# A change to a kernel

A Trainium2 kernel in Tile. Each change is traced through the code before it is run; then its result is given, and at the end why.

## The inputs

From the reference program:

~~~python
D_MODEL = 1024
BATCH = 1
SEQ = 1024
DEPTH = 2
N_MIXERS = 2
N_MLA = (DEPTH + 1) // 2
N_SSM = DEPTH // 2
MLA_HEADS = 8
QK_NOPE = 128
QK_ROPE = 64
V_DIM = 128
Q_LORA = 256
KV_LORA = 128
ROPE_THETA = 10000.0
Q_BLOCK = 128
SSM_WIDTH = D_MODEL
GROUP_CH = 16
N_GROUPS = SSM_WIDTH // GROUP_CH
STATE = 64
DT_MIN = 0.001
DT_MAX = 0.1
D_FF = 4 * D_MODEL
ALPHA = (2 * DEPTH) ** 0.25
BETA = (8 * DEPTH) ** -0.25
LN_EPS = 1e-5
RMS_EPS = 1e-6
kernel_name = "hybrid_mla_s5_deepnorm_adaln"
~~~

The reference program's inputs, by name, type and shape:

~~~text
x: float32 [1, 1024, 1024]
c: float32 [1, 1024]
positions: int32 [1, 1024]
mla_w_in: float32 [1, 1024, 448]
mla_q_norm: float32 [1, 256]
mla_w_qb: float32 [1, 256, 1536]
mla_kv_norm: float32 [1, 128]
mla_w_kvb: float32 [1, 128, 2048]
mla_w_o: float32 [1, 1024, 1024]
ssm_w_in: float32 [1, 1024, 1024]
ssm_log_dt: float32 [1, 64]
ssm_a_re: float32 [1, 64, 64]
ssm_a_im: float32 [1, 64, 64]
ssm_b_re: float32 [1, 64, 64, 16]
ssm_b_im: float32 [1, 64, 64, 16]
ssm_c_re: float32 [1, 64, 16, 64]
ssm_c_im: float32 [1, 64, 16, 64]
ssm_d: float32 [1, 1024]
ssm_w_glu: float32 [1, 1024, 1024]
ssm_b_glu: float32 [1, 1024]
ssm_w_out: float32 [1, 1024, 1024]
mlp_w1: float32 [2, 1024, 4096]
mlp_b1: float32 [2, 4096]
mlp_w2: float32 [2, 4096, 1024]
mlp_b2: float32 [2, 1024]
mod_mix_w: float32 [2, 1024, 3072]
mod_mix_b: float32 [2, 3072]
mod_ffn_w: float32 [2, 1024, 3072]
mod_ffn_b: float32 [2, 3072]
ln_mix_g: float32 [2, 1024]
ln_mix_b: float32 [2, 1024]
ln_ffn_g: float32 [2, 1024]
ln_ffn_b: float32 [2, 1024]
~~~

## The kernel

This version passes the check below. Parts that the changes do not touch are left out, as marked.

~~~python
import math
from contextlib import ExitStack
import concourse.bass as bass
import concourse.tile as tile
from concourse import mybir
from concourse._compat import with_exitstack
from concourse.masks import make_identity
F32 = mybir.dt.float32
F32R = mybir.dt.float32r
I32 = mybir.dt.int32
AF = mybir.ActivationFunctionType
ALU = mybir.AluOpType
# ... lines 13 to 25 left out
ALPHA = 4.0 ** 0.25
# ... lines 27 to 33 left out
def kernel_body(
# ... lines 35 to 39 left out
    ssm_c_re, ssm_c_im, ssm_d, ssm_w_glu, ssm_b_glu, ssm_w_out,
    mlp_w1, mlp_b1, mlp_w2, mlp_b2,
    mod_mix_w, mod_mix_b, mod_ffn_w, mod_ffn_b,
    ln_mix_g, ln_mix_b, ln_ffn_g, ln_ffn_b,
    out,
    dbg=None,
):
    nc = tc.nc
    V, S, P, PE, SY = nc.vector, nc.scalar, nc.gpsimd, nc.tensor, nc.sync
    PSUM = bass.MemoryType.PSUM
    DRAM = bass.MemoryType.DRAM
    def pool(name, bufs=1, side="left", space=None):
# ... lines 52 to 56 left out
        return tc.alloc_tile_pool(**kw)
    def tap(name, ap):
        if dbg is not None and name in dbg:
            SY.dma_start(dbg[name], ap)
    def f32(ap):
# ... lines 62 to 68 stand in the diff
        PE.matmul(ps, ll, rh, start=False, stop=stop)
    cst = pool("cst")
    ident = cst.tile([128, 128], F32, name="ident")
    make_identity(nc, ident)
    ones = cst.tile([128, 128], F32, name="ones")
    P.memset(ones, 1.0)
    cmask = cst.tile([128, 128], F32, name="cmask")
    P.memset(cmask, 0.0)
    P.affine_select(out=cmask, in_=cmask, pattern=[[-1, 128]], compare_op=ALU.is_ge,
                    fill=NEG, base=0, channel_multiplier=1)
    vt1 = cst.tile([128, 128], F32, name="vt1")
# ... lines 80 to 88 left out
    P.memset(sgn[0:64], -1.0)
    P.memset(sgn[64:128], 1.0)
    P.memset(nsgn[0:64], 1.0)
    P.memset(nsgn[64:128], -1.0)
    drm = pool("drm", space=DRAM)
    def vmodb(i, m):
        return vt1[:, i * 24 + m * 8: i * 24 + m * 8 + 8]
    VC = 96
# ... lines 97 to 115 stand in the diff
        vyy()
        V.scalar_tensor_tensor(tmp, tmp, -40.0 / 3.0, tmp, ALU.add, ALU.mult)
        V.tensor_scalar(tmp, tmp, 80.0, -3.0 / 256.0, ALU.add, ALU.mult)
        V.tensor_tensor(y, y, tmp, ALU.mult)
    def rnd(dst, src, mul):
        V.tensor_scalar(dst, src, mul, MAGIC, ALU.mult, ALU.add)
        V.tensor_scalar(dst, dst, MAGIC, None, ALU.subtract)
    def vexp(wp, dst, src, n, pre):
# ... lines 124 to 127 left out
        V.tensor_scalar(xx, src, 88.72, -87.33, ALU.min, ALU.max)
# ... lines 129 to 138 left out
        V.tensor_scalar(kk, src, -87.33, None, ALU.is_gt)
        V.tensor_tensor(dst, dst, kk, ALU.mult)
    def sincos(wp, co, si, th, n, pre, pool_eng=False):
# ... lines 142 to 147 left out
        E = P if pool_eng else V
        w = wp.tile([128, n], F32, name=pre + "w") if pool_eng else None
        def ts(out, a, c1, c2):
            E.tensor_scalar(out, a, c1, c2, ALU.mult, ALU.add)
        def mul_add(out, a, c1, b):
            if pool_eng:
                ts(w, a, c1, 0.0)
                E.tensor_tensor(out, w, b, ALU.add)
            else:
                E.scalar_tensor_tensor(out, a, c1, b, ALU.mult, ALU.add)
        def add_mul(out, a, c1, b):
            if pool_eng:
                ts(w, a, 1.0, c1)
                E.tensor_tensor(out, w, b, ALU.mult)
            else:
                E.scalar_tensor_tensor(out, a, c1, b, ALU.add, ALU.mult)
        def rnd_(out, a, c1):
            ts(out, a, c1, MAGIC)
            ts(out, out, 1.0, -MAGIC)
# ... lines 167 to 172 left out
        E.tensor_tensor(z, r, r, ALU.mult)
        ts(s, z, -1.9515295891e-4, 8.3321608736e-3)
        E.tensor_tensor(s, s, z, ALU.mult)
        add_mul(s, s, -1.6666654611e-1, z)
        add_mul(s, s, 1.0, r)
        ts(r, z, 2.443315711809948e-5, -1.388731625493765e-3)
        E.tensor_tensor(r, r, z, ALU.mult)
        add_mul(r, r, 4.166664568298827e-2, z)
        add_mul(r, r, -0.5, z)
        ts(r, r, 1.0, 1.0)
        if pool_eng:
            E.tensor_tensor(z, m, m, ALU.mult)
            ts(w, z, -1.0, 7.0)
            E.tensor_tensor(k, w, z, ALU.mult)
            ts(k, k, 1.0 / 6.0, 0.0)
        else:
            E.scalar_tensor_tensor(k, m, -1.0, m, ALU.mult, ALU.max)
        ts(q, k, -1.0, 1.0)
        ts(k, k, -1.0, 2.0)
        E.tensor_tensor(m, m, k, ALU.mult)
        E.tensor_tensor(co, r, q, ALU.mult)
        E.tensor_tensor(k, s, m, ALU.mult)
        E.tensor_tensor(co, co, k, ALU.subtract)
        E.tensor_tensor(si, s, q, ALU.mult)
        E.tensor_tensor(k, r, m, ALU.mult)
        E.tensor_tensor(si, si, k, ALU.add)
# ... lines 199 to 221 left out
    def load_mod(m, half, part):
# ... lines 223 to 225 left out
        if (m, half) == (1, 0):
            cs_ = slice(part * 256, part * 256 + 256)
            SY.dma_start(w[:, :, cs_], mix0[:, :, m, cs_])
        else:
            ks = slice(part * 4, part * 4 + 4)
# ... lines 231 to 254 left out
    ps = tr4()
# ... lines 256 to 267 left out
    def xT_of(t):
        hi = hp_.tile([128, 8, 128], F32R, tag="xh", name="xh", bufs=5)
        lo = hp_.tile([128, 8, 128], F32R, tag="xl", name="xl", bufs=5)
# ... lines 271 to 278 left out
    def mod_cols(m, half, cols):
# ... lines 280 to 283 left out
        sl = slice(128 * cols[0], 128 * cols[0] + n)
# ... lines 285 to 298 left out
    def scaled(k):
        hi, lo = (hp_.tile([128, 448], F32R, tag=g, name=g, bufs=8) for g in ("wh", "wl"))
        wk.append((hi, lo))
        S.activation(hi, wraw[k], AF.Copy, scale=sc1[:, 1, k:k + 1])
# ... lines 303 to 338 left out
    for dst, src in (
        (v1[0:48], mod_mix_b.rearrange(r1, p=128)),
        (v1[48:96], mod_ffn_b.rearrange(r1, p=128)),
        (v1[VQN:VQN + 2], mla_q_norm.rearrange(r1, p=128)),
        (v1[VKN:VKN + 1], mla_kv_norm.rearrange(r1, p=128)),
        (v1[VGLU:VGLU + 8], ssm_b_glu.rearrange(r1, p=128)),
        (v2[0:64], mlp_b1.rearrange(r1, p=128)),
    ):
        SY.dma_start(dst, src)
    for i, src in enumerate((ln_mix_g, ln_mix_b, ln_ffn_g, ln_ffn_b)):
        SY.dma_start(v2[64 + 16 * i:80 + 16 * i], src.rearrange(r1, p=128))
# ... lines 350 to 353 left out
    for i in range(32):
        P.memset(inv[:, i:i + 1], INV_FREQ[i])
    ang = f1.tile([128, 8, 32], F32, name="ang")
    V.tensor_copy(pos_f, posI)
    P.tensor_tensor(ang, pos_f.unsqueeze(2).to_broadcast([128, 8, 32]),
# ... lines 359 to 362 left out
    S.activation(rp1.rearrange("p t a b f -> p t (a b) f"), cosT.unsqueeze(2).to_broadcast([128, 8, 4, 32]), AF.Copy)
    for b in range(2):
        S.activation(rp2[:, :, :, b], sinT.unsqueeze(2).to_broadcast([128, 8, 2, 32]), AF.Copy, scale=2.0 * b - 1.0)
    zn = {}
    def latents(ts):
        n = len(ts)
        t0 = ts[0]
        ss = f0.tile([128, 4, 2], F32, tag="ss", name="ss", bufs=2)
        for i, t in enumerate(ts):
# ... lines 372 to 374 left out
            S.activation(junk, z[:, 0:256], AF.Square, accum_out=ss[:, i, 0:1])
            junk = f0.tile([128, 256], F32, tag="junk", name="junk")
            S.activation(junk[:, 0:128], z[:, 256:384], AF.Square, accum_out=ss[:, i, 1:2])
# ... lines 378 to 382 left out
        rsqrt(ss[:, 0:n].rearrange(fl), ry[:, 0:n].rearrange(fl), rt[:, 0:2 * n], ri[:, 0:2 * n])
        for i, t in enumerate(ts):
# ... lines 385 to 390 left out
            P.tensor_tensor(t1, zpe, rp1[:, t, 0], ALU.mult)
            for h in range(2):
                P.tensor_tensor(t2[:, h], zpe[:, 1 - h], rp2[:, t, 0, h], ALU.mult)
            kp = z[:, 384:512].rearrange("p (a b f) -> p a b f", a=2, b=2)
            for a in range(2):
                P.tensor_tensor(kp[:, a], t1, t2, ALU.add)
    for t in range(8):
        zn[t] = f0.tile([128, 512], F32, tag="zn", name="zn", bufs=8)
        if t == 7:
            for v, vt in ((v1, vt1), (v2, vt2)):
# ... lines 401 to 407 left out
        if t < 4:
            S.activation(zn[t][:, 0:448], zt[t][:, 0:448], AF.Copy)
# ... lines 410 to 424 left out
    def latent_cols(b, tile):
        cs_ = slice(512 * b, 512 * b + 512)
        for blk in (0, 1, 3, 2):
# ... lines 428 to 430 left out
            if blk < 3:
                hi = cqh[:, blk, cs_] if blk < 2 else ckh[:, cs_]
                lo = cql[:, blk, cs_] if blk < 2 else ckl[:, cs_]
                gcol = vt1[:, VQN + blk:VQN + blk + 1]
                S.activation(hi, ps, AF.Copy, scale=gcol)
                V.scalar_tensor_tensor(lo, ps, gcol, f32(hi), ALU.mult, ALU.subtract)
            else:
                S.activation(kO[0:64, cs_], ps[0:64], AF.Copy)
                S.activation(kE[64:128, cs_], ps[64:128], AF.Copy)
                V.tensor_tensor(kE[0:64, cs_], ps[0:64], f32(kO[0:64, cs_]), ALU.subtract)
                V.tensor_tensor(kO[64:128, cs_], ps[64:128], f32(kE[64:128, cs_]), ALU.subtract)
    def rot_cols(b):
        for src, dst in ((rp1, rC), (rp2, rS)):
            ps = tr4()
            for i in range(4):
                PE.transpose(ps[:, i * 128:(i + 1) * 128], src[:, 4 * b + i].rearrange("p a b f -> p (a b f)"), ident)
            S.activation(dst[:, 512 * b:512 * b + 512], ps, AF.Copy)
# ... lines 448 to 452 left out
    grow = cst.tile([128, 1024], F32, name="grow0")
    gffn = cst.tile([128, 1024], F32, name="gffn")
    ap2 = pool("ap2")
    ap3 = pool("ap3")
    bg_p = pool("bg_p")
    ps_j = pool("ps_j", bufs=1, space=PSUM)
    ps_o = pool("ps_o", bufs=1, space=PSUM)
    ps_s = [pool(f"ps_s{i}", space=PSUM) for i in range(2)]
    class Halves:
        def __init__(self, tiles):
            h = [t_[:, i * 512:i * 512 + 512] for t_ in tiles for i in range(2)]
            self.a, self.r, self.ia, self.ir, self.pend = h[0:2], h[2:], 0, 0, []
        def acc(self):
            self.ia += 1
            return self.a[self.ia % 2]
        def raw(self):
            self.ir += 1
            return self.r[self.ir % len(self.r)]
        def flush(self):
            todo, self.pend = self.pend, []
            for f in todo:
                f()
    def mod_flush(hv):
        yield
        hv.flush()
    def mod_block(wsrc, bsrc, bcols, m, kind, dst, psp, hv, drow=None, on_pool=False):
        for h in range(2):
            acc = hv.acc()
            c0 = m * 1024 + h * 512
            for kc in range(8):
                r = hv.raw()
                (P if on_pool and hv.ia <= 6 else SY).dma_start(r, wsrc[kc * 128:(kc + 1) * 128, c0:c0 + 512])
                if kc == 0:
                    P.tensor_scalar(acc, r, csT[:, 0:1], 0.0, ALU.mult, ALU.add)
                elif on_pool:
                    P.tensor_scalar(r, r, csT[:, kc:kc + 1], 0.0, ALU.mult, ALU.add)
                    P.tensor_tensor(acc, acc, r, ALU.add)
                else:
                    V.scalar_tensor_tensor(acc, r, csT[:, kc:kc + 1], acc, ALU.mult, ALU.add)
                if kc % 2:
                    yield
            hv.flush()
            hv.pend.append(lambda h=h, acc=acc: mod_end(bsrc, bcols, m, h, kind, dst, psp, hv, acc, drow))
    def mod_end(bsrc, bcols, m, h, kind, dst, psp, hv, acc, drow):
        c0 = m * 1024 + h * 512
        sl = slice(h * 512, h * 512 + 512)
        if kind == "row":
            r = hv.raw()
            SY.dma_start(r, bsrc[c0:c0 + 512].partition_broadcast(128))
        ps = psp()
        if kind == "row":
            PE.matmul(ps, ones, acc, start=True, stop=True)
            V.scalar_tensor_tensor(r if drow is not None else dst[:, sl], ps, 1.0, r, ALU.add, ALU.add)
            if drow is not None:
                SY.dma_start(drow[:, sl], r[0:1])
        else:
            for k in range(4):
                PE.matmul(ps[:, k:k + 1], acc[:, k * 128:(k + 1) * 128], ones[:, 0:1], start=True, stop=True)
            ks = slice(4 * h, 4 * h + 4)
            V.scalar_tensor_tensor(dst[:, ks], ps[:, 0:4], 1.0 if m == 1 else 0.0, bcols[:, ks], ALU.add, ALU.add)
# ... lines 513 to 519 left out
    def mod_all(n, wsrc, bsrc, boff, l, i, gate_dst, psp, hv, drow=None, on_pool=False):
        for m in range(2):
            yield from mod_block(wsrc, bsrc, vt1[:, boff + m * 8:boff + m * 8 + 8], m, "col", shs[n][:, m],
                                 psp, hv, on_pool=on_pool)
        hv.pend.append(lambda: ln_cols(n, l, i, shs[n]))
        yield from mod_block(wsrc, bsrc, None, 2, "row", gate_dst, psp, hv, drow, on_pool)
    def chain(*gens):
        for g in gens:
            yield from g
    def step(gen, n=1, late=0):
# ... lines 530 to 533 left out
        for _ in range(n):
            next(gen, None)
    pj = lambda: ps_j.tile([128, 512], F32, tag="pj", name="pj")
    hv = Halves([bg_p.tile([128, 1024], F32, name=f"mb{i}") for i in range(2)])
    bg = chain(mod_block(mod_mix_w[0], mod_mix_b[0], None, 2, "row", grow, pj, hv, on_pool=True),
               mod_all(0, mod_ffn_w[0], mod_ffn_b[0], 48, 0, 0, gffn, pj, hv, on_pool=True), mod_flush(hv))
    wq_r = mla_w_qb[0].rearrange("(k p) (h e) -> p k h e", p=128, h=8)
    W = {}
    def load_pair(hp):
# ... lines 543 to 552 left out
        split(qh, ql, rq)
        split(kh, kl, rk)
        W[hp] = (qh, ql, kh, kl)
    Q, K_, ST, VV = {}, {}, {}, {}
    def evac_split(ps, tag, bufs, ap_):
        h = ap_.tile([128, 512], F32R, tag=tag + "h", name=tag + "h", bufs=bufs)
        l = ap_.tile([128, 512], F32R, tag=tag + "l", name=tag + "l", bufs=bufs)
        S.activation(h, ps, AF.Copy)
        V.tensor_tensor(l, ps, f32(h), ALU.subtract)
        return h, l
    def qpe(hp, I):
        if I == 0:
            load_pair(hp)
        qh, ql, kh, kl = W[hp]
        cs_ = slice(I * 512, I * 512 + 512)
        ps = pj()
        for k in range(2):
            mm3(ps, qh[:, k, 256:384], ql[:, k, 256:384], cqh[:, k, cs_], cql[:, k, cs_], k == 0, k == 1)
        qr = ap1.tile([128, 512], F32, tag="qr", name="qr", bufs=1)
        qs = ap1.tile([128, 512], F32, tag="qs", name="qs", bufs=1)
        S.activation(qr, ps, AF.Copy)
        for a in range(4):
            b = a ^ 1
            SY.dma_start(qs[32 * a:32 * a + 32], qr[32 * b:32 * b + 32])
        V.tensor_tensor(qr, qr, rC[:, cs_], ALU.mult)
        V.tensor_tensor(qs, qs, rS[:, cs_], ALU.mult)
        V.tensor_tensor(qr, qr, qs, ALU.add)
        e = ap2.tile([128, 512], F32R, tag="stE", name="stE", bufs=3)
        o = ap2.tile([128, 512], F32R, tag="stO", name="stO", bufs=3)
        S.activation(e[0:64], qr[0:64], AF.Copy)
# ... lines 583 to 601 left out
    def proj(h, I):
        hp, hh = divmod(h, 2)
        qh, ql, kh, kl = W[hp]
        cs_ = slice(I * 512, I * 512 + 512)
        ps = pj()
        for k in range(2):
            sl = slice(hh * 128, hh * 128 + 128)
# ... lines 609 to 611 left out
        ps = pj() if I else tr4()
        sl = slice(hh * 256, hh * 256 + 128)
        mm3(ps, kh[:, sl], kl[:, sl], ckh[:, cs_], ckl[:, cs_], True, True)
        K_[h, I] = evac_split(ps, "k", 3, ap2)
        yield
    PT = {}
    def score(h, i):
        I = i // 4
        w = (i + 1) * 128
        ps = ps_s[i % 2].tile([128, 1024], F32, tag="s", name="s")
        qsl = slice((i % 4) * 128, (i % 4) * 128 + 128)
        qh, ql = Q[h, I]
        st = ST[h, I]
        for cc in range((w + 511) // 512):
# ... lines 626 to 631 left out
            ks, kx = (kE, kO) if h % 2 == 0 else (kO, kE)
            ksl = slice(512 * cc, 512 * cc + n)
            PE.matmul(o, st[:, qsl], ks[:, ksl], start=False, stop=False)
# ... lines 635 to 638 left out
        V.reduce_max(mx[:, 0:1], ps[:, 0:w], axis=AX.X)
        V.tensor_scalar(mx[:, 1:2], mx[:, 0:1], -SM_SCALE, None, ALU.mult)
        p = ap3.tile([128, w], F32, tag=f"p{i}", name="p", bufs=1)
        S.activation(p, ps[:, 0:w], AF.Exp, bias=mx[:, 1:2], scale=SM_SCALE, accum_out=mx[:, 2:3])
        V.reciprocal(mx[:, 3:4], mx[:, 2:3])
        if i < 2:
            P.tensor_scalar(p, p, mx[:, 3:4], 0.0, ALU.mult, ALU.add)
        else:
            S.activation(p, p, AF.Copy, scale=mx[:, 3:4])
        PT[h, i] = p
    def pv(h, I):
        hp, hh = divmod(h, 2)
        o = ps_o.tile([128, 512], F32, tag="o", name="o")
        nk = 4 * I + 4
        for kt in range(nk):
            j0 = max(kt - 4 * I, 0)
            tp = tr4()
            for j in range(j0, 4):
                PE.transpose(tp[:, j * 128:j * 128 + 128], PT[h, 4 * I + j][:, kt * 128:kt * 128 + 128], ident)
# ... lines 658 to 660 left out
            S.activation(ph[:, c0:512], tp[:, c0:512], AF.Copy)
            V.tensor_tensor(pl_[:, c0:512], tp[:, c0:512], f32(ph[:, c0:512]), ALU.subtract)
# ... lines 663 to 669 left out
            yield
        S.activation(oT[I][:, h], o, AF.Copy)
    units = [(h, I) for h in range(8) for I in range(2)]
    tiles = [(h, 4 * I + i) for h, I in units for i in range(4)]
    qpe(0, 0)
    step(proj(*units[0]), 100)
    for i in range(4):
        score(*tiles[i])
# ... lines 678 to 682 left out
    oT = [pa1.tile([128, 8, 512], F32, tag="pa", name="oT") for _ in range(2)]
    qpe(0, 1)
    step(proj(*units[1]), 100)
    for n, (h, I) in enumerate(units):
        pr = proj(*units[n + 2]) if n + 2 < len(units) else iter(())
        vp = vproj(*units[n + 1]) if n + 1 < len(units) else iter(())
        pvg = pv(h, I)
        for i in range(4):
            s_ = 4 * n + 4 + i
            if s_ < len(tiles):
                if s_ // 4 == n + 2:
                    step(pr, 100)
                score(*tiles[s_])
            step(pvg, 1 if I == 0 else 2)
# ... lines 697 to 703 left out
        step(bg, 2)
    step(bg, 100)
    for I in range(2):
        tap(f"oT{I}", oT[I])
# ... lines 708 to 710 left out
    X = [xp.tile([128, 1024], F32, tag="X", name="X") for t in range(8)]
    pa2 = pool("pa2", bufs=2, side="right")
    psT = pool("psT", bufs=2, space=PSUM)
    psA = pool("psA", bufs=2, space=PSUM)
    psM = pool("psM", bufs=4, space=PSUM)
    def pa_tiles(shape, dt, name):
        return [p_.tile(shape, dt, tag="pa", name=name) for p_ in (pa2, pa2, pa1, pa1)]
    def mm_half():
        return psM.tile([128, 512], F32, tag="mm", name="mm")
    def mm_tile():
        return [mm_half() for _ in range(2)]
    def accumulate(t, ps):
        for h in range(2):
            xh = X[t][:, h * 512:h * 512 + 512]
            V.tensor_tensor(xh, xh, ps[h], ALU.add)
    def tr_tile():
# ... lines 727 to 733 stand in the diff
        ti = cst.tile([128, 1], I32, tag="bni", name="bni", bufs=2)
        for h in range(2):
            xh = X[t][:, h * 512:h * 512 + 512]
            if add is not None:
                V.tensor_tensor(xh, xh, add[h], ALU.add)
# ... lines 739 to 751 stand in the diff
        m = 4 // g
        hi, lo = A[ts[0] // 4]
        c0 = (ts[0] % 4) * 128
        for k0 in range(0, 8, m):
            ps = (tile or tr_tile)()
            for k in range(m):
                for i, t in enumerate(ts):
                    o = (k * g + i) * 128
                    PE.transpose(ps[:, o:o + 128], X[t][:, (k0 + k) * 128:(k0 + k + 1) * 128], ident)
            for k in range(m):
                q = ps[:, k * g * 128:(k + 1) * g * 128]
                S.activation(q, q, AF.Identity, bias=bcol[:, n, k0 + k:k0 + k + 1], scale=acol[:, n, k0 + k:k0 + k + 1])
# ... lines 764 to 793 stand in the diff
        order = [(i, hf, k) for k in range(8) for i, hf in one] if k_outer else [(i, hf, k) for i, hf in one for k in range(8)]
        for i, hf, k in order:
            sl = slice(hf * 512, hf * 512 + 512)
            mm3(ps[i][hf], *lhs[i](k), w(k)[0][:, sl], w(k)[1][:, sl], k == 0, k == 7)
        return ps
    wp = pool("wp", bufs=2)
    wo_p = [pool(f"wo_p{i}") for i in range(3)]
    wo_k = [wo_p[0 if k < 2 else 1 if k < 7 else 2] for k in range(8)]
    WO = [(wo_k[k].tile([128, 1024], F32R, name=f"woh{k}"), wo_k[k].tile([128, 1024], F32R, name=f"wol{k}"))
# ... lines 803 to 809 stand in the diff
        if t % 2 == 0:
            hl = [wp.tile([128, 8, 128], F32R, tag=g, name="oh", bufs=1) for g in ("k4", "a4")]
        elif t in (3, 5):
            hl = [wp.tile([128, 8, 128], F32R, tag="wr", name="oh") for _ in range(2)]
        else:
            hl = [wp.tile([128, 4, 128], F32R, tag="r2", name="oh", bufs=4) for _ in range(4)]
        n = 16 // len(hl)
        parts = [(k0, k0 + n) for k0 in range(0, 8, n)]
        if t < 2:
            parts = [(a, b) for p_ in parts for a, b in ((p_[0], min(p_[1], 7)), (7, p_[1])) if a < b]
        for a, b in parts:
            i = 2 * (a // n)
            for I in range(2):
# ... lines 823 to 829 stand in the diff
        for h in range(2):
            xh = X[t][:, h * 512:h * 512 + 512]
            V.scalar_tensor_tensor(xh, xh, ALPHA, ps[h], ALU.mult, ALU.add)
        norm(t)
        ts = {3: range(4), 6: (4, 5), 7: (6, 7)}.get(t, ())
# ... lines 835 to 843 stand in the diff
               for i in range(2)]
        w2b = [(c[1][:, 0], c[1][:, 1]), (c[1][:, 2], c[1][:, 3]), (c[2][:, 0], c[2][:, 1])]
        ab = [c[2][:, 2], c[2][:, 3]] + [c[3][:, i] for i in range(4)]
# ... lines 847 to 853 stand in the diff
        def w1_buf(j):
            return w1x if j == 0 else w1b[j % 2]
        def w2_buf(j):
            return w2b[j % 3] if j < last else tuple(q.rearrange("p k f -> p (k f)") for q in w1b[1])
        def a2_buf(j, h):
            return ab[3 * h + j % 3] if j < last else w1b[0][h].rearrange("p k f -> p (k f)").rearrange(
                "p (s f) -> p s f", s=2)
        def load1(j):
            if j >= NJ:
                return
            r = wp.tile([128, 8, 128], F32, tag="wr", name="w1r")
            SY.dma_start(r, w1r[j])
            split(*w1_buf(j), r)
        def load2(j):
# ... lines 868 to 876 stand in the diff
            while credit[0] >= 1.0:
                step(bg)
                credit[0] -= 1.0
        def mm1(j, h):
            wh, wl = w1_buf(j)
            hh, hl = hT[h]
            ps = a1_tile()
            for k in range(8):
                mm3(ps, wh[:, k], wl[:, k], hh[:, k], hl[:, k], k == 0, k == 7)
            if l == 0 and j == 3 and h == 0:
                hv.r += [wp.tile([128, 512], F32, tag="r2", name="mr", bufs=4) for _ in range(4)]
            a2 = a2_buf(j, h)
            S.activation(ps, ps, AF.Relu, bias=vt2[:, l * 32 + j:l * 32 + j + 1])
            S.activation(ps, ps, AF.Square)
            S.activation(a2[:, 0], ps, AF.Copy)
            V.tensor_tensor(a2[:, 1], ps, f32(a2[:, 0]), ALU.subtract)
            tick(2.0)
        def mm2(js, h):
            for t in range(4 * h, 4 * h + 4):
                ps = mm_tile()
                sl = slice((t % 4) * 128, (t % 4) * 128 + 128)
                for hf in range(2):
                    cs_ = slice(hf * 512, hf * 512 + 512)
                    for j in js:
                        a2, (wh, wl) = a2_buf(j, h), w2_buf(j)
                        mm3(ps[hf], a2[:, 0, sl], a2[:, 1, sl], wh[:, cs_], wl[:, cs_], j == js[0], j == js[-1])
                if js[-1] == last:
                    finish(t, ps)
                else:
                    accumulate(t, ps)
# ... lines 907 to 920 stand in the diff
            if g:
                mm1(j, 0)
            mm1(j, 1)
            load2(j)
            mm2((j - 2, j - 1), 0)
# ... lines 926 to 929 left out
            load2(j + 1)
# ... lines 931 to 933 left out
        load2(last - 1)
        mm1(last, 0)
        mm1(last, 1)
        load2(last)
# ... lines 938 to 941 left out
    for t in range(8):
        SY.dma_start(X[t], xr[t])
    ps01 = o_tiles(lhs, WO.__getitem__, True)
    nxt = o_stage(2)
    o_end(0, ps01[0])
    o_end(1, ps01[1])
    for t in range(2, 8):
        ps = o_tiles([nxt], WO.__getitem__, t == 7)[0]
        if t < 7:
            nxt = o_stage(t + 1)
            if t == 6:
                hT[1] = [pa1.tile([128, 8, 512], F32R, tag="pa", name="hT") for _ in range(2)]
            o_end(t, ps)
# ... lines 955 to 957 left out
    cont = containers([pb.tile([128, 4096], F32R, tag="pb", name="pb") for _ in range(4)])
    w1x = tuple(wp.tile([128, 8, 128], F32R, tag=g, name="w1x", bufs=1) for g in ("k4", "a4"))
    prm_d = drm.tile([16, 128, 6, 512], F32, name="prm_d")
    x_d = drm.tile([8, 128, 1024], F32, name="x_d")
# ... lines 962 to 964 left out
    def s5_basics(wp):
        class Slices:
            def __init__(self):
                self.t, self.i = wp.tile([128, 1088], F32, tag="r4", name="sl"), 0
            def tile(self, shape, dt, name=None):
                self.i += 1
                r_ = self.t[:, (self.i - 1) * NG:self.i * NG]
                return r_ if dt == F32 else r_.bitcast(dt)
# ... lines 973 to 976 left out
        for src, dst in ((ssm_a_re, lr), (ssm_a_im, li)):
            raw = wp.tile([128, 128], F32, tag="r2", name="araw", bufs=4)
            for h in range(2):
                SY.dma_start(raw[0:64, h * 64:h * 64 + 64], src[0])
# ... lines 981 to 983 left out
        SY.dma_start(t1, ssm_log_dt[0].partition_broadcast(128))
        yield
        vexp(sa, dt, t1, NG, "qe")
        V.tensor_tensor(t1, lr, dt, ALU.mult)
        yield
        vexp(sa, mg, t1, NG, "qe")
        V.tensor_tensor(t1, li, dt, ALU.mult)
        yield
        sincos(Slices(), co, si, t1, NG, "qs")
        yield
# ... lines 994 to 1000 left out
        V.tensor_scalar(nr, ssr[:, ABR], 1.0, None, ALU.subtract)
# ... lines 1002 to 1007 left out
        V.tensor_tensor(t1, t1, t2, ALU.subtract)
# ... lines 1009 to 1011 left out
        yield
        for i in range(3):
# ... lines 1014 to 1018 left out
            V.tensor_tensor(co, t1, t2, ALU.subtract)
# ... lines 1020 to 1022 left out
        yield
    def s5_params(wp):
        yield from s5_basics(wp)
        rk = wp.tile([128, NG, GC], F32, tag="k4", name="rk5", bufs=1)
        zero = wp.tile([128, 112], F32, tag="r2", name="zero5", bufs=4)
        P.memset(zero, 0.0)
# ... lines 1029 to 1031 left out
        for sb in range(4):
            g0 = 16 * sb
            gs = slice(g0, g0 + 16)
            tA = wp.tile([128, 1088], F32, tag="r4", name="tA")
            tB = wp.tile([128, 1088], F32, tag="r4", name="tB")
            tC = wp.tile([128, 1024], F32, tag="a4", name="tC", bufs=1)
# ... lines 1038 to 1041 left out
            tmp = tC[:, 512:1024].rearrange("p (i f) -> p i f", i=2)
            def cm(dst, src, m):
                sh = list(src.shape)
                n = sh[2] * sh[3]
                ta, tb = [tmp[:, i, 0:2 * n].rearrange("p (i a b) -> p i a b", i=2, b=sh[3]) for i in range(2)]
                for t_, i in ((ta, 0), (tb, 1)):
                    V.tensor_tensor(t_, src, m[:, i].unsqueeze(1).to_broadcast(sh), ALU.mult)
                V.tensor_tensor(dst[:, 0], ta[:, 0], tb[:, 1], ALU.subtract)
# ... lines 1050 to 1060 left out
            yield
            powers(R[:, :, 16:32], 8, 15)
            cm(H[:, :, :, 1:2], R[:, :, 16:32, 8:9], R[:, :, 16:32, 8:9])
            yield
            powers(H, 1, 7)
            for i in range(2):
                for h in range(2):
                    r = slice(64 * h, 64 * h + 64)
                    S.activation(xy[r, i], H[r, i ^ h], AF.Copy, scale=-1.0 if (i, h) == (1, 0) else 1.0)
            yield
            p1 = wp.tile([128, 16, 16], F32, tag="r2", name="p1", bufs=4)
            p2 = wp.tile([128, 16, 16], F32, tag="r2", name="p2", bufs=4)
# ... lines 1073 to 1077 left out
            tq = wp.tile([128, 16, 16], F32, tag="r2", name="tq", bufs=4)
            P.tensor_tensor(bb1, p1, col(CR), ALU.mult)
            P.tensor_tensor(tq, p2, col(CIS), ALU.mult)
            P.tensor_tensor(bb1, bb1, tq, ALU.add)
            P.tensor_tensor(bb2, p1, col(CI), ALU.mult)
            P.tensor_tensor(tq, p2, col(CRS), ALU.mult)
            P.tensor_tensor(bb2, bb2, tq, ALU.subtract)
            yield
            cn = wp.tile([128, 2, 2, 2, 64], F32, tag="r2", name="cn", bufs=4)
            for blk in range(2):
                rows = slice((2 * sb + blk) * 128, (2 * sb + blk + 1) * 128)
                for v, pair in enumerate(((ssm_c_re, ssm_c_im), (ssm_c_im, ssm_c_re))):
                    for h in range(2):
                        SY.dma_start(cn[:, v, blk, h], pair[h][0].rearrange("g c p -> (g c) p")[rows])
# ... lines 1092 to 1096 left out
            yield
            for bb in range(4):
# ... lines 1099 to 1101 left out
                def comb(x1, y1, x2, y2, op):
                    t1 = wp.tile([128, 512], F32, tag="r2", name="cb1", bufs=4)
                    t2 = wp.tile([128, 512], F32, tag="r2", name="cb2", bufs=4)
                    v1_, v2_ = [q.rearrange("p (a b c) -> p a b c", a=4, b=8) for q in (t1, t2)]
                    P.tensor_tensor(v1_, x1, y1, ALU.mult)
                    P.tensor_tensor(v2_, x2, y2, ALU.mult)
# ... lines 1108 to 1111 left out
                a_ = comb(pw(0, 0), lo_(bb1), pw(1, 0), lo_(bb2), ALU.subtract)
# ... lines 1113 to 1115 left out
                ev = wp.tile([128, 512], F32, tag="r2", name="ev", bufs=4)
                S.activation(ev, ps, AF.Copy)
                SY.dma_start(prm_d[b, :, 0], ev)
                ev = wp.tile([128, 512], F32, tag="r2", name="ev", bufs=4)
                ev4, ps4 = [q.rearrange("p (g i f) -> p g i f", g=4, i=2) for q in (ev, ps)]
                S.activation(ev4[:, :, 0], ps4[:, :, 1], AF.Copy)
                S.activation(ev4[:, :, 1], ps4[:, :, 0], AF.Copy, scale=-1.0)
# ... lines 1123 to 1128 left out
                yield
                w_ = comb(pw(0, 1), lo_(d1), pw(1, 1), lo_(d2), ALU.add)
                SY.dma_start(prm_d[b, :, 2], w_)
                nw = wp.tile([128, 512], F32, tag="r2", name="nw", bufs=4)
                S.activation(nw[0:64], w_[0:64], AF.Copy, scale=-1.0)
                SY.dma_start(prm_d[b, 0:64, 3], w_[64:128])
                SY.dma_start(prm_d[b, 64:128, 3], nw[0:64])
                yield
# ... lines 1137 to 1141 left out
                yield
        dd = wp.tile([128, 1088], F32, tag="r4", name="dd")[0:16, 0:1024]
        SY.dma_start(dd, ssm_d[0].partition_broadcast(16))
        dd = dd.rearrange("p (g c) -> p g c", c=16)
        V.tensor_tensor(dd, dd, ident[0:16, 0:16].unsqueeze(1).to_broadcast([16, NG, 16]), ALU.mult)
        V.tensor_tensor(rk[0:16], rk[0:16], dd, ALU.add)
        for s in range(8):
            SY.dma_start(kd[:, :, 112 + 16 * s:128 + 16 * s].rearrange("g a c -> a g c"), rk[16 * s:16 * s + 16])
        yield
    def tr512():
        return tr_tile()
    hv = Halves([wp.tile([128, 1024], F32, tag="r4", name="mb") for _ in range(2)])
    bg = chain(mod_all(1, mod_mix_w[1], mod_mix_b[1], 24, 0, 1, grow, tr512, hv),
               mod_all(2, mod_ffn_w[1], mod_ffn_b[1], 72, 1, 0, None, tr512, hv, g_d), mod_flush(hv), s5_params(wp))
    T5 = {}
    gTf = []
    kdr = kd.rearrange("g a f -> a g f")
    wir = ssm_w_in[0].rearrange("(k p) f -> p k f", p=128)
    WI = {}
    def u_load(qr):
        WI[qr] = [xp.tile([128, 2, 2, 256], F32R, tag="X", name="wi") for _ in range(4)]
        for i in range(4):
            if i % 2 == 0:
# ... lines 1165 to 1171 stand in the diff
            hh, hl = [q[:, k, (s % 4) * 128:(s % 4) * 128 + 128] for q in T5["h"][s // 4]]
            w_ = WI[qr][k // 2]
            mm3(ps, hh, hl, w_[:, k % 2, 0], w_[:, k % 2, 1], k == 0, k == 7)
        S.activation(U[:, qr % 2, :, 7 - s], ps.rearrange("p (g c) -> p g c", g=16), AF.Copy)
    def finish0(t, ps):
# ... lines 1177 to 1196 stand in the diff
    BK = {}
    def front(b):
        pt = pb.tile([128, 8, 4, 128], F32, tag="pb", name="pt")
        SY.dma_start(pt[:, 0:6].rearrange("p a b c -> p a (b c)"), prm_d[b])
        if b % 2 == 0:
            tz = wp.tile([128, 8, 128], F32, tag="r4", name="tz")
# ... lines 1203 to 1206 left out
        ps = tr_tile()
# ... lines 1208 to 1212 left out
        S.activation(ug.rearrange("p g n -> p (g n)"), ps, AF.Copy)
# ... lines 1214 to 1219 left out
            zz = wp.tile([128, 2, 4, 128], F32, tag="wr", name="zz")
            zc, zs = zz[:, 0], zz[:, 1]
        else:
            zc, zs = [wp.tile([128, 4, 128], F32, tag="r2", name="zz", bufs=4) for _ in range(2)]
# ... lines 1224 to 1231 left out
        for z_, eng, i in ((zc, P, 4), (zs, V, 5)):
            eng.memset(z_[:, :, 0:1], 0.0)
            eng.tensor_tensor(z_[:, :, 1:128], w[:, :, 0:127], pt[:, i, :, 0:127], ALU.mult)
        BK[b] = (pt, ug, zs, zc, tzG[0], tzG[1])
    def back(b):
        pt, ug, zs, zc, tz, G = BK.pop(b)
        py = a1_tile()
# ... lines 1239 to 1247 left out
        S.activation(G[:, :, c0:c0 + 64].rearrange("p t (g c) -> p g t c", c=16),
                     py.rearrange("p (g t c) -> p g t c", g=4, t=8), AF.Gelu_apprx_tanh)
        if b % 2:
            k = b // 2
            gTf.append(xp.tile([128, 1024], F32, tag="X", name="gTf"))
            for h in range(2):
# ... lines 1254 to 1256 left out
                S.activation(gTf[k][:, h * 512:h * 512 + 512], ps, AF.Copy)
# ... lines 1258 to 1261 left out
    for b in range(16):
        if b in (0, 3, 7):
            u_load((0, 3, 7).index(b) + 1)
        qr, s0, s1 = strips.get(b, (0, 0, 0))
        for s in range(s0, s1):
            u_strip(qr, s)
# ... lines 1268 to 1270 left out
    while BK:
        back(min(BK))
    q = pa_tiles([128, 4, 1024], F32R, "gT")
    gTh = [q[k // 4][:, k % 4] for k in range(8)]
    gTl = [q[2 + k // 4][:, k % 4] for k in range(8)]
# ... lines 1276 to 1281 stand in the diff
        SY.dma_start(r, wgr[m])
        gh, gl = [wp.tile([128, 8, 128], F32R, tag=g, name="wg", bufs=n)
                  for g, n in ((("r4", 2), ("r4", 2)) if m % 2 == 0 else (("k4", 1), ("a4", 1)))]
        split(gh, gl, r)
        for hf in range(2):
            sl = slice(hf * 512, hf * 512 + 512)
# ... lines 1288 to 1307 stand in the diff
        return lambda k: (zT[t // 4][0][:, k, sl], zT[t // 4][1][:, k, sl])
# ... lines 1309 to 1315 stand in the diff
            residual(t, g, b)
            SY.dma_start(outr[t], X[t])
            return
        mu, rs = stats(t, ps)
        for h in range(2):
            sl = slice(h * 512, h * 512 + 512)
            V.scalar_tensor_tensor(X[t][:, sl], X[t][:, sl], mu, g[:, sl], ALU.subtract, ALU.mult)
            V.scalar_tensor_tensor(X[t][:, sl], X[t][:, sl], rs, b[:, sl], ALU.mult, ALU.add)
            SY.dma_start(outr[t][:, sl], X[t][:, sl])
    mixer = None
    for t0, n in ((0, 3), (3, 1), (4, 1), (5, 1), (6, 1), (7, 1)):
        for t, ps in zip(range(t0, t0 + n), o_tiles([z_of(t) for t in range(t0, t0 + n)], WO.__getitem__, n > 1)):
            accumulate(t, ps)
            norm(t)
            if t % 4 == 3:
                hT[t // 4] = [pb.tile([128, 8, 512], F32R, tag="pb", name="hT") for _ in range(2)]
# ... lines 1332 to 1344 stand in the diff
_INS = ['x', 'c', 'positions', 'mla_w_in', 'mla_q_norm', 'mla_w_qb', 'mla_kv_norm', 'mla_w_kvb', 'mla_w_o',
        'ssm_w_in', 'ssm_log_dt', 'ssm_a_re', 'ssm_a_im', 'ssm_b_re', 'ssm_b_im', 'ssm_c_re', 'ssm_c_im',
        'ssm_d', 'ssm_w_glu', 'ssm_b_glu', 'ssm_w_out', 'mlp_w1', 'mlp_b1', 'mlp_w2', 'mlp_b2',
        'mod_mix_w', 'mod_mix_b', 'mod_ffn_w', 'mod_ffn_b', 'ln_mix_g', 'ln_mix_b', 'ln_ffn_g', 'ln_ffn_b']
_OUTS = [((1, 1024, 1024), 'float32')]
def kernel(**inputs):
# ... lines 1351 to 1357 left out
    for name in _INS:
        a = _np.ascontiguousarray(inputs[name])
        arrays[f"in_{name}_dram"] = a
        args.append(nc.dram_tensor(f"in_{name}_dram", a.shape, _mybir.dt.from_np(a.dtype), kind="ExternalInput").ap())
    for i, (shape, dtype) in enumerate(_OUTS):
        dt = _mybir.dt.from_np(_np.dtype(dtype))
        args.append(nc.dram_tensor(f"out_{i}_dram", shape, dt, kind="ExternalOutput").ap())
# ... lines 1365 to 1369 left out
~~~

## The check

Each version is built for the chip and then run in the instruction-level simulator with its race detector on. The run must end, and the outputs must be finite and agree with the reference within bounds. A version can fail by a data race, a semaphore race, a deadlock, NaN or inf, wrong values, a read of memory that it has not written, or a refusal by the build. The simulator fills memory that was never written with NaN and refuses most reads of bytes that still belong to an earlier tile. Tile gives a tile its slot at its first write; tiles of one tag take their slots in the order in which the code first writes them, while other ready work may be reordered; a deadlock over slots is found when the kernel is built.

## Change 1, to the kernel above

~~~diff
--- before.py
+++ after.py
@@ -62,7 +62,7 @@
         return ap.bitcast(F32)
     def split(hi, lo, src, eng=None):
         S.activation(hi, src, AF.Copy)
-        V.tensor_tensor(lo, src, f32(hi), ALU.subtract)
+        (eng or V).tensor_tensor(lo, src, f32(hi), ALU.subtract)
     def mm3(ps, lh, ll, rh, rl, start, stop):
         PE.matmul(ps, lh, rh, start=start, stop=False)
         PE.matmul(ps, lh, rl, start=False, stop=False)
@@ -97,19 +97,19 @@
     VQN = 104
     VKN = 106
     VGLU = 107
-    def rsqrt(v, y, tmp, ti):
+    def rsqrt(v, y, tmp, ti, E=V):
         def vyy():
             V.tensor_tensor(tmp, v, y, ALU.mult)
             V.tensor_tensor(tmp, tmp, y, ALU.mult)
         V.tensor_scalar(ti, v.bitcast(I32), 1, None, ALU.logical_shift_right)
         V.tensor_scalar(y.bitcast(I32), ti, -1.0, 1597463007.0, ALU.mult, ALU.add)
         if v.shape[-1] == 1:
-            V.tensor_scalar(tmp, y, y, v, ALU.mult, ALU.mult)
-            V.tensor_scalar(y, tmp, -3.0, y, ALU.add, ALU.mult)
-            V.tensor_scalar(tmp, y, y, v, ALU.mult, ALU.mult)
-            V.tensor_scalar(tmp, tmp, -40.0 / 3.0, tmp, ALU.add, ALU.mult)
-            V.tensor_scalar(tmp, tmp, 80.0, -3.0 / 256.0, ALU.add, ALU.mult)
-            V.tensor_scalar(y, y, tmp, None, ALU.mult)
+            E.tensor_scalar(tmp, y, y, v, ALU.mult, ALU.mult)
+            E.tensor_scalar(y, tmp, -3.0, y, ALU.add, ALU.mult)
+            E.tensor_scalar(tmp, y, y, v, ALU.mult, ALU.mult)
+            E.tensor_scalar(tmp, tmp, -40.0 / 3.0, tmp, ALU.add, ALU.mult)
+            E.tensor_scalar(tmp, tmp, 80.0, -3.0 / 256.0, ALU.add, ALU.mult)
+            E.tensor_scalar(y, y, tmp, 0.0, ALU.mult, ALU.add)
             return
         vyy()
         V.scalar_tensor_tensor(y, tmp, -3.0, y, ALU.add, ALU.mult)
@@ -727,7 +727,7 @@
         return psT.tile([128, 512], F32, tag="tr", name="tr")
     def a1_tile():
         return psA.tile([128, 512], F32, tag="a1", name="a1")
-    def stats(t, add=None):
+    def stats(t, add=None, E=V):
         st = cst.tile([128, 2, 6], F32, tag="bst", name="bst", bufs=2)
         mv = cst.tile([128, 2], F32, tag="bmv", name="bmv", bufs=2)
         y = cst.tile([128, 4], F32, tag="bny", name="bny", bufs=2)
@@ -739,13 +739,14 @@
             V.bn_stats(st[:, h], xh)
         V.bn_aggr(mv, st.rearrange("p a b -> p (a b)"))
         V.tensor_scalar(y[:, 0:1], mv[:, 1:2], LN_EPS, None, ALU.add)
-        rsqrt(y[:, 0:1], y[:, 1:2], y[:, 2:3], ti)
+        rsqrt(y[:, 0:1], y[:, 1:2], y[:, 2:3], ti, E)
         return mv[:, 0:1], y[:, 1:2]
     def norm(t):
-        scaled_rows(t, *stats(t))
-    def scaled_rows(t, mu, rs):
+        E = P if t < 7 else V
+        scaled_rows(t, *stats(t, E=E), E)
+    def scaled_rows(t, mu, rs, E=V):
         nm = cst.tile([128, 1], F32, tag="bnm", name="bnm", bufs=2)
-        V.tensor_scalar(nm, mu, rs, -1.0, ALU.mult, ALU.mult)
+        E.tensor_scalar(nm, mu, rs, -1.0, ALU.mult, ALU.mult)
         S.activation(X[t], X[t], AF.Identity, bias=nm, scale=rs)
     def to_hT(ts, n, A, tile=None):
         g = len(ts)
@@ -764,30 +765,29 @@
             v = ps.rearrange("p (k f) -> p k f", k=m)
             ks, cs_ = slice(k0, k0 + m), slice(c0, c0 + 128 * g)
             S.activation(hi[:, ks, cs_], v, AF.Copy)
-            V.tensor_tensor(lo[:, ks, cs_], v, f32(hi[:, ks, cs_]), ALU.subtract)
+            last_ = V.tensor_tensor(lo[:, ks, cs_], v, f32(hi[:, ks, cs_]), ALU.subtract)
+        return last_.ins
     def residual(t, ra, rb):
         P.tensor_tensor(X[t], X[t], ra, ALU.mult)
         P.tensor_tensor(X[t], X[t], rb, ALU.add)
-    def res_rows(wp, g, b, al=ALPHA, gb2=None, rb_=2):
-        ra = wp.tile([128, 1024], F32, tag="r4", name="ra", bufs=rb_)
-        rb = wp.tile([128, 1024], F32, tag="r4", name="rb", bufs=rb_)
-        SY.dma_start(ra, g.partition_broadcast(128))
-        SY.dma_start(rb, b.partition_broadcast(128))
+    def res_row(wp, v, al=ALPHA, gb2=None, name="rb"):
+        r = wp.tile([128, 1024], F32, tag="r4", name=name, bufs=2)
+        SY.dma_start(r, v.partition_broadcast(128))
         if al != 1.0:
-            P.tensor_scalar(ra, ra, al, 0.0, ALU.mult, ALU.add)
-            P.tensor_scalar(rb, rb, al, 0.0, ALU.mult, ALU.add)
+            P.tensor_scalar(r, r, al, 0.0, ALU.mult, ALU.add)
         if gb2 is not None:
             gate, b2 = gb2
             t = wp.tile([128, 1024], F32, tag="wr", name="rt")
             SY.dma_start(t, b2.partition_broadcast(128))
             P.tensor_tensor(t, t, gate, ALU.mult)
-            P.tensor_tensor(rb, rb, t, ALU.add)
-        return ra, rb
+            P.tensor_tensor(r, r, t, ALU.add)
+        return r
     def out_weight(wp, src, gate, k, hi, lo, eng=None):
         r = wp.tile([128, 1024], F32, tag="wr", name="wor")
-        SY.dma_start(r, src[k * 128:(k + 1) * 128, :])
+        d = SY.dma_start(r, src[k * 128:(k + 1) * 128, :])
         (eng or V).tensor_tensor(r, r, gate, ALU.mult)
         split(hi, lo, r)
+        return d.ins
     def o_tiles(lhs, w, k_outer=False):
         ps = [mm_tile() if i < 2 else [a1_tile(), a1_tile()] for i in range(len(lhs))]
         one = [(i, hf) for i in range(len(lhs)) for hf in range(2)]
@@ -803,7 +803,7 @@
           for k in range(8)]
     for k in range(8):
         out_weight(wp, mla_w_o[0], grow, k, *WO[k], eng=P if k in (0, 1, 2, 3) else V)
-    ra, rb = res_rows(wp, ln_mix_g[0], ln_mix_b[0], gb2=(gffn, mlp_b2[0]))
+    rb = res_row(wp, ln_mix_b[0], gb2=(gffn, mlp_b2[0]))
     tok = lambda ap: ap[0].rearrange("(n t) d -> t n d", t=8)
     xr = tok(x)
     def o_stage(t):
@@ -823,7 +823,7 @@
                 sl = slice(64 * I, 64 * I + 64)
                 ks = slice(a % n, a % n + b - a)
                 split(hl[i][:, ks, sl], hl[i + 1][:, ks, sl],
-                      oT[I].rearrange("p h (n s) -> p h n s", s=8)[:, a:b, :, t])
+                      oT[I].rearrange("p h (n s) -> p h n s", s=8)[:, a:b, :, t], P if t > 2 else V)
         return lambda k: (hl[2 * (k // n)][:, k % n], hl[2 * (k // n) + 1][:, k % n])
     hT = [[pa2.tile([128, 8, 512], F32R, tag="pa", name="hT") for _ in range(2)], None]
     def o_end(t, ps):
@@ -835,9 +835,7 @@
         if t == 7:
             step(mixer)
         if ts:
-            to_hT(ts, 0, hT, mm_half if t == 7 else None)
-        for t in ts:
-            residual(t, ra, rb)
+            return to_hT(ts, 0, hT, mm_half if t == 7 else None)
     def containers(tiles):
         c = [t_.rearrange("p (u f) -> p u f", u=4) for t_ in tiles]
         w1b = [(c[0][:, 2 * i].rearrange("p (k f) -> p k f", k=8), c[0][:, 2 * i + 1].rearrange("p (k f) -> p k f", k=8))
@@ -847,7 +845,7 @@
         ab = [a.rearrange("p (s f) -> p s f", s=2) for a in ab]
         return w1b, w2b, ab
     NJ = FF // 128
-    def mlp(l, hT, bufs_, gate, wp, bg, finish, w1x, pace=0.0):
+    def mlp(l, hT, bufs_, gate, wp, bg, finish, w1x, rb, pace=0.0):
         w1b, w2b, ab = bufs_
         w1r = mlp_w1[l].rearrange("(k p) (j f) -> j p k f", p=128, f=128)
         last = NJ - 1
@@ -868,9 +866,10 @@
             if j >= NJ:
                 return
             r = wp.tile([128, 1024], F32, tag="wr", name="w2r")
-            SY.dma_start(r, mlp_w2[l][j * 128:(j + 1) * 128, :])
+            d = SY.dma_start(r, mlp_w2[l][j * 128:(j + 1) * 128, :])
             V.tensor_tensor(r, r, gate, ALU.mult)
             split(*w2_buf(j), r)
+            return d.ins
         credit = [0.0]
         def tick(w):
             credit[0] += w * pace
@@ -907,14 +906,19 @@
                     tick(1.0)
         for j in range(3):
             load1(j)
-        yield
+        split_ = yield
         for j in range(3):
             mm1(j, 0)
-            yield
+            split_ = (yield) or split_
         mm1(0, 1)
         mm1(1, 1)
-        load2(0)
-        load2(1)
+        with tc.issue_after(split_):
+            load2(0)
+            d = load2(1)
+        with tc.issue_after(d):
+            ra = res_row(wp, ln_mix_g[l], name="ra")
+        for t in range(8):
+            residual(t, ra, rb)
         for g in range(NJ // 2 - 2):
             j = 2 * g + 2
             load1(j + 1)
@@ -1165,7 +1169,7 @@
                 r2 = wp.tile([128, 2, 2, 256], F32, name="wir", **(dict(tag="a4", bufs=1) if qr else dict(tag="wr")))
             r = r2[:, i % 2]
             SY.dma_start(r, wir[:, 2 * i:2 * i + 2, qr * 256:qr * 256 + 256])
-            split(WI[qr][i][:, :, 0], WI[qr][i][:, :, 1], r)
+            split(WI[qr][i][:, :, 0], WI[qr][i][:, :, 1], r, V if qr else P)
     def u_strip(qr, s):
         ps = a1_tile()[:, 0:256]
         for k in range(8):
@@ -1177,20 +1181,17 @@
         accumulate(t, ps)
         if t == 0:
             step(bg, 1000)
-            T5["rows"] = res_rows(wp, ln_ffn_g[0], ln_ffn_b[0])
             q = [p_.tile([128, 8, 512], F32R, tag=g, name="h5") for p_, g in ((pa2, "pa"), (pa2, "pa"), (pa1, "pa"), (pb, "pb"))]
             T5["h"] = [q[0:2], q[2:4]]
         norm(t)
+        SY.dma_start(x_d[t], X[t])
         if t % 2:
-            to_hT((t - 1, t), 1, T5["h"])
-            for t_ in (t - 1, t):
-                residual(t_, *T5["rows"])
-                SY.dma_start(x_d[t_], X[t_])
+            to_hT((t - 1, t), 1, T5["h"], mm_half if t == 7 else None)
         if t == 5:
             u_load(0)
-    mixer = mlp(0, hT, cont, gffn, wp, bg, finish0, w1x, pace=0.6)
+    mixer = mlp(0, hT, cont, gffn, wp, bg, finish0, w1x, rb, pace=0.6)
     next(mixer)
-    o_end(7, ps)
+    mixer.send(o_end(7, ps))
     step(mixer, 100)
     U = pa1.tile([128, 2, 16, 8, GC], F32, tag="pa", name="U")
     tzG = {}
@@ -1276,6 +1277,11 @@
     for k in range(8):
         split(gTh[k], gTl[k], gTf[k])
     zT = [[pb.tile([128, 8, 512], F32R, tag="pb", name="zT") for _ in range(2)] for _ in range(2)]
+    r5 = [[wp.tile([128, 512], F32, tag="r2", name="r5", bufs=4) for _ in range(2)] for _ in range(2)]
+    for v, q in zip((ln_ffn_g[0], ln_ffn_b[0]), r5):
+        for h in range(2):
+            SY.dma_start(q[h], v[h * 512:h * 512 + 512].partition_broadcast(128))
+            P.tensor_scalar(q[h], q[h], ALPHA, 0.0, ALU.mult, ALU.add)
     wgr = ssm_w_glu[0].rearrange("(k p) (j f) -> j p k f", p=128, f=128)
     for m in range(8):
         r = wp.tile([128, 8, 128], F32, tag="wr", name="wgr")
@@ -1288,20 +1294,26 @@
             ps = a1_tile()
             for k in range(8):
                 mm3(ps, gh[:, k], gl[:, k], gTh[k][:, sl], gTl[k][:, sl], k == 0, k == 7)
-            sg = wp.tile([128, 512], F32, tag="r2", name="sg", bufs=4)
-            gg = wp.tile([128, 512], F32, tag="r2", name="gg", bufs=4)
-            S.activation(sg, ps, AF.Sigmoid, bias=vt1[:, VGLU + m:VGLU + m + 1])
-            V.tensor_tensor(gg, gTf[m][:, sl], sg, ALU.mult)
-            split(zT[hf][0][:, m], zT[hf][1][:, m], gg)
+            S.activation(ps, ps, AF.Sigmoid, bias=vt1[:, VGLU + m:VGLU + m + 1])
+            V.tensor_tensor(ps, gTf[m][:, sl], ps, ALU.mult)
+            split(zT[hf][0][:, m], zT[hf][1][:, m], ps)
     q = pa_tiles([128, 4, 1024], F32R, "wo")
     WO = [(q[k // 4][:, k % 4], q[2 + k // 4][:, k % 4]) for k in range(8)]
     SY.dma_start(gffn, g_d[0].partition_broadcast(128))
     for k in range(8):
-        out_weight(wp, ssm_w_out[0], grow, k, *WO[k])
-    ra, rb = res_rows(wp, ln_mix_g[1], ln_mix_b[1], gb2=(gffn, mlp_b2[1]))
+        d = out_weight(wp, ssm_w_out[0], grow, k, *WO[k])
     X = [xp.tile([128, 1024], F32, tag="X", name="X") for t in range(8)]
-    for t in range(8):
+    def reload(t):
         SY.dma_start(X[t], x_d[t])
+        for i, op in enumerate((ALU.mult, ALU.add)):
+            for h in range(2):
+                xh = X[t][:, h * 512:h * 512 + 512]
+                P.tensor_tensor(xh, xh, r5[i][h], op)
+    for t in range(7):
+        reload(t)
+    with tc.issue_after(d):
+        reload(7)
+    rb = res_row(wp, ln_mix_b[1], gb2=(gffn, mlp_b2[1]))
     hT = [None, None]
     def z_of(t):
         sl = slice((t % 4) * 128, (t % 4) * 128 + 128)
@@ -1309,7 +1321,7 @@
     outr = tok(out)
     def finish1(t, ps):
         if t == 0:
-            T5["rows"] = res_rows(wp, ln_ffn_g[1], ln_ffn_b[1], al=1.0)
+            T5["rows"] = [res_row(wp, v, al=1.0) for v in (ln_ffn_g[1], ln_ffn_b[1])]
         g, b = T5["rows"]
         if t < 6:
             scaled_rows(t, *stats(t, ps))
@@ -1332,13 +1344,12 @@
                 if t == 7:
                     cont = containers(pa_tiles([128, 4096], F32R, "ct"))
                     w1x = tuple(wp.tile([128, 8, 128], F32R, tag=g, name="w1x", bufs=1) for g in ("k4", "a4"))
-                    mixer = mlp(1, hT, cont, gffn, wp, iter(()), finish1, w1x)
+                    mixer = mlp(1, hT, cont, gffn, wp, iter(()), finish1, w1x, rb)
                     next(mixer)
                     step(mixer)
                 for ts in ((4, 5), (6, 7)) if t == 7 else (range(4),):
-                    to_hT(ts, 2, hT, mm_half if t == 7 else None)
-                    for t_ in ts:
-                        residual(t_, ra, rb)
+                    split_ = to_hT(ts, 2, hT, mm_half if t == 7 else None)
+    mixer.send(split_)
     step(mixer, 100)
     for p_ in (pb, wp, psM, psA, psT, pa2, xp, pa1, drm, cst):
         p_.release()
~~~

### Trace

1. The diff, in order.
- `split` honours `eng`. Callers passing one: `o_stage` (P for t > 2) and `u_load` (P for qr = 0).
- `rsqrt`, `stats` and `scaled_rows` take an engine; `norm` passes P for t < 7.
- `to_hT` returns its last V instruction. `res_rows` becomes `res_row`, one `r4` tile per call. `out_weight` and `load2` return their DMA.
- Layer 0 allocates only `rb` before the output projection. `o_end` drops its residuals and returns.
- `mlp` takes `rb`, receives `split_` by `send`, builds `ra` in tag `r4` after `load2(1)`, then runs all eight residuals.
- `finish0` stores normalised X; `reload` applies `r5` (four `r2` tiles) later.
- GLU temporaries `sg` and `gg` become in-place PSUM work.
- `finish1` builds its rows with `res_row`; the layer 1 mixer is driven by `send`.

2. Engine legality of the `split` change. `o_stage` reads `oT[I]` (SBUF) and `f32(hi)` (SBUF), and writes `hl[i+1]` (SBUF). `u_load` reads `r2` and `WI`, also SBUF. No PSUM operand reaches P there. The GLU `split(..., ps)` gives no engine, so V reads the PSUM tile. Closed.

3. P in `rsqrt`. The operands are slices of `y` in `cst`, which is SBUF. `E.tensor_scalar(y, y, tmp, 0.0, ALU.mult, ALU.add)` gives y·tmp + 0, the same value as before. The integer seed stays on V. `scaled_rows(t, *stats(t, E=E), E)` binds mu, rs, E. Each tile has 128 partitions and each lane reads its own partition. Tile orders V to P to S through these tiles. Closed.

4. Generator protocol, layer 0. `next(mixer)` stops at `split_ = yield`. `o_end(7)` runs `step(mixer)`, so `split_` is None, `mm1(0, 0)` runs, and it stops at the first loop yield. `mixer.send(ins)` makes `split_` the instruction, runs `mm1(1, 0)` and yields. `step(mixer, 100)` sends None, and `(None) or split_` keeps the instruction. `issue_after(split_)` therefore gets a real one. Layer 1 runs the same sequence. Closed.

5. Does moving the residual alter X values? `to_hT` for all t precedes the final resumption, and `mm2`, the first accumulator, is coded after the residual loop. For layer 0's end, `x_d[t]` holds normalised X, and `reload` multiplies by ALPHA·g and adds ALPHA·b, as the old rows did. Values are kept.

6. `r5` and tag `r2` (4 slots). All four are live from before the GLU loop to `reload(7)`. The former GLU users `sg` and `gg` are gone, `out_weight` uses `wr`, `res_row` uses `r4` and `wr`, and `hv.r +=` is guarded by `l == 0`. No later `r2` first write sits between them. Closed.

7. GLU in PSUM. `V.tensor_tensor(ps, gTf[m][:, sl], ps, ALU.mult)` has one PSUM input and an fp32 PSUM output. The Trainium skill's PSUM page allows VectorE at most one PSUM tensor input and 4-byte writes. Closed.

8. Tag `r4` in `wp`. `wp = pool("wp", bufs=2)` and `res_row` says `bufs=2`: two slots. Layer 0's first writes in code order:
- `rb = res_row(...)` is written by its DMA before the projection: slot A. Its readers after `res_row` itself are the `P.tensor_tensor(X[t], X[t], rb, ALU.add)` of eight residuals, now inside `mlp`.
- The `hv = Halves([wp.tile([128, 1024], F32, tag="r4", name="mb") ...])` tiles get no slot until written. `a` is the two halves of mb0, `r` the two halves of mb1.
- `ra = res_row(wp, ln_mix_g[l], name="ra")`, inside `mlp`.

9. Question: when does `bg` first write mb, relative to `ra`? `o_end(7)` calls `step(mixer)`, which runs `mm1(0, 0)`. That ends in `tick(2.0)`; with `pace=0.6` the credit becomes 1.2, so `step(bg)` runs once and leaves 0.2. The chain enters `mod_all(1, ...)`, then `mod_block` with h = 0. `acc` is a half of mb0, and `r = hv.raw()` is a half of mb1. kc = 0 issues `SY.dma_start(r, ...)`, writing mb1: slot B. Then `P.tensor_scalar(acc, r, csT[:, 0:1], ...)` is the first write of mb0. Four lines of `step` are left out; its printed loop calls `next(gen, None)`.

10. Further ticks before `ra`: `mm1(1, 0)` takes the credit to 1.4, `mm1(2, 0)` to 1.6, `mm1(0, 1)` to 1.8 and `mm1(1, 1)` to 2.0, giving more `bg` steps, all before `ra = res_row(...)`. The `r4` order is thus rb, mb1, mb0, ra.

11. Follow the slots. A is rb, B is mb1. mb0 needs A or B. Slot B is not released: mb1 is the raw buffer that later `mod_block` trips keep using, and their accumulation goes into mb0. Slot A is released only after residual(7, ra, rb). Every residual first multiplies X[t] by `ra`. `ra` cannot be written before mb0 has its slot, since tiles of a tag are first written in code order, and both slots are taken anyway. So mb0 waits for rb, rb waits for the residuals, the residuals wait for ra, and ra waits behind mb0.

12. Can reordering save it, as in the version before? There ra and rb held both slots, mb waited behind them, and the residuals of t = 6 and 7, though coded after the first `bg` step, needed neither mb tile. Ready work could run and free both slots. Now the residuals need a third `r4` tile coded after mb, so no ready instruction frees a slot. `tc.issue_after(d)` only adds order edges and frees nothing.

13. Layer 1, briefly: `bg` is `iter(())`, so `r4` sees rb, ra, then the two `finish1` rows. Those wait for residuals that are already supplied. No cycle there.

14. Weighing: engine choices, values, the send protocol, `r2` reuse and PSUM operands all close. The layer 0 `r4` order is a cycle on every schedule, met while slots are assigned at build time. The forecast is a deadlock over slots; the only reserve is the omitted lines of `step`.

Verdict before the run: it deadlocks (chance of passing: 4 in 100).

### Result

The version deadlocked.

~~~text
DeadlockException: Deadlock detected!
Tile mb_5035 (needed by I-5100, InstTensorScalarPtr from kernel.py::486) is waiting for a slot of tag 'r4' of pool 'wp' (bufs=2); all of that tag's slots are held by mb_5036, rb_4285.
Tile araw_6764 (needed by I-6765, InstDMACopy from kernel.py::984) is waiting for a slot of tag 'r2' of pool 'wp' (bufs=4); all of that tag's slots are held by mr_5453, mr_5454, mr_5455, mr_5456.
Tile tC_7757 (needed by I-7760, InstMemset from kernel.py::1061) is waiting for a slot of tag 'a4' of pool 'wp' (bufs=1); all of that tag's slots are held by tC_7058.
Tile mm_5382 (needed by I-5384, InstMatmult from kernel.py::67) is waiting for a slot of tag 'mm' (without tag= or offset=, a tile's tag is its name) of pool 'psM' (bufs=4); all of that tag's slots are held by mm_5346, mm_5347, mm_5362, mm_5363.
Tile a1_5589 (needed by I-5590, InstMatmult from kernel.py::67) is waiting for a slot of tag 'a1' (without tag= or offset=, a tile's tag is its name) of pool 'psA' (bufs=2); all of that tag's slots are held by a1_5428, a1_5547.
Tile w1r_5742 (needed by I-5743, InstDMACopy from kernel.py::863) is waiting for a slot of tag 'wr' of pool 'wp' (bufs=2); all of that tag's slots are held by w2r_5580, w2r_5655.
If the tiles on a line above must be live at the same time, raise bufs= for their tag or give some of them another tag.
  line 1376, in kernel: with _tile.TileContext(nc, schedule_with_timeline_sim=True) as tc:
~~~

## Trying a fix

Steps 9 to 11 found this fault. `mb_5035` is mb0, needed by I-5100, the `P.tensor_scalar(acc, ...)` of kc = 0; its two `r4` slots are held by `mb_5036` (mb1) and `rb_4285`. A repair must give `ra` its slot before `bg` starts; the mixer's entry does so in both layers.

~~~diff
--- before.py
+++ after.py
@@ -907,4 +907,5 @@
         for j in range(3):
             load1(j)
+        ra = res_row(wp, ln_mix_g[l], name="ra")
         split_ = yield
         for j in range(3):
@@ -915,7 +916,5 @@
         with tc.issue_after(split_):
             load2(0)
-            d = load2(1)
-        with tc.issue_after(d):
-            ra = res_row(wp, ln_mix_g[l], name="ra")
+            load2(1)
         for t in range(8):
             residual(t, ra, rb)
~~~

The `r4` order becomes rb, ra, mb1, mb0. The eight residuals need neither mb tile, so they can run past the blocked `bg` work and free both slots. The six `bg` steps coded before them reach no `mod_end` and so take no PSUM tile. Layer 1 keeps rb, ra, then the two final rows. The tile sizes and slot counts stay the same. The remaining risk is a later slot or race fault that this deadlock hid. Chance of passing: 84 in 100.

The patched version passed the check.

The pass confirms that giving `ra` its slot before `bg` starts cures the fault; it was not run on a chip. The forecast's "six `bg` steps" is false in floating point: the last sum stays just below 2.0, so five run, and still none reaches `mod_end`. Given up is the `tc.issue_after(d)` edge that held back `ra`'s load. The forecast's "must" is stricter than the rule: the cycle needs `ra` to wait behind mb0 for an `r4` slot, so taking `ra` out of that tag would break it too. Placing `ra` in two `r2` halves is such a candidate, untested.

## Why change 1 failed

The rule that decides the case is the check's statement about Tile: tiles of one tag are first written in code order, whatever other ready work is reordered. Before the change, `res_rows` wrote both rows ahead of mb, and the residuals needed no later `r4` tile. They could therefore run past the waiting `bg` work and free both slots.

On a chip. The build stops while the instructions are being ordered, so no program exists and nothing reaches a chip.

The trace in hindsight. Steps 8 to 11 decided it, and step 12's contrast with the version before holds in the printed lines. Step 10's last credit is 2.0 in decimals but falls just short of it in floating point, which costs one `bg` step and leaves the order of `r4` as traced. Step 9 rested partly on the left-out lines of `step`; the deadlock settles that `bg` did advance before `ra`. Step 13 is not settled by the failure: the patched version passes, but it writes `ra` earlier in layer 1 too.

To carry over. When a tile's allocation is moved later, list the first writes of its tag in code order, background generator steps included, and check that no tile ahead of it waits for a slot that only the moved tile's readers can free.
